# A change to a kernel

A Trainium2 kernel in Tile for eight cores. Each change is traced through the code before it is run; then its result is given, and at the end why.

## The inputs

From the reference program:

~~~python
D_MODEL = 1024
BATCH = 1
SEQ = 512
DEPTH = 1
N_META = 16
GRID_W = 64
Q_BLOCK = 128
EPS = 1e-6
A_HEADS = 8
A_HEAD_DIM = 64
A_QK_WIDTH = A_HEADS * 2 * A_HEAD_DIM
A_V_WIDTH = A_HEADS * 2 * A_HEAD_DIM
B_HEADS = 8
B_KV_HEADS = 2
B_GROUP = B_HEADS // B_KV_HEADS
B_HEAD_DIM = 128
B_Q_WIDTH = B_HEADS * B_HEAD_DIM
B_KV_WIDTH = B_KV_HEADS * B_HEAD_DIM
ROPE_THETA = 10000.0
SPLITS = (A_QK_WIDTH, A_QK_WIDTH, A_V_WIDTH, B_Q_WIDTH, B_KV_WIDTH, B_KV_WIDTH, D_MODEL, D_MODEL)
IN_WIDTH = sum(SPLITS)
N_EXPERTS = 16
EXPERT_FF = 512
CAPACITY_FACTOR = 2
kernel_name = 'hybrid_diffattn_axialgqa_ecmoe_encoder'
_drawn_inputs = setup_float32
def setup_float32(seed: int = 0) -> dict:
    key = jax.random.key(0)
    ks = jax.random.split(key, 24)
    f32 = jnp.float32
    def nrm(k, shape, scale):
        return jax.random.normal(k, shape, f32) * scale
    def gain(k, shape):
        return 1.0 + 0.02 * jax.random.normal(k, shape, f32)
    return {
        'x': nrm(ks[0], (BATCH, SEQ, D_MODEL), 1.0),
        'meta_tokens': nrm(ks[1], (N_META, D_MODEL), 1.0),
        'g_mix': gain(ks[2], (DEPTH, D_MODEL)),
        'w_in': nrm(ks[3], (DEPTH, D_MODEL, IN_WIDTH), D_MODEL ** -0.5),
        'lambda_q1': nrm(ks[4], (DEPTH, A_HEAD_DIM), 0.1),
        'lambda_k1': nrm(ks[5], (DEPTH, A_HEAD_DIM), 0.1),
        'lambda_q2': nrm(ks[6], (DEPTH, A_HEAD_DIM), 0.1),
        'lambda_k2': nrm(ks[7], (DEPTH, A_HEAD_DIM), 0.1),
        'g_subln': gain(ks[8], (DEPTH, 2 * A_HEAD_DIM)),
        'g_qnorm': gain(ks[9], (DEPTH, B_HEAD_DIM)),
        'g_knorm': gain(ks[10], (DEPTH, B_HEAD_DIM)),
        'w_branch_a': nrm(ks[11], (DEPTH, A_V_WIDTH, D_MODEL), A_V_WIDTH ** -0.5),
        'w_branch_b': nrm(ks[12], (DEPTH, B_Q_WIDTH, D_MODEL), B_Q_WIDTH ** -0.5),
        'w_out': nrm(ks[13], (DEPTH, D_MODEL, D_MODEL), D_MODEL ** -0.5),
        'g_ffn': gain(ks[14], (DEPTH, D_MODEL)),
        'w_router': nrm(ks[15], (DEPTH, D_MODEL, N_EXPERTS), D_MODEL ** -0.5),
        'w_gate': nrm(ks[16], (DEPTH, N_EXPERTS, D_MODEL, EXPERT_FF), D_MODEL ** -0.5),
        'w_up': nrm(ks[17], (DEPTH, N_EXPERTS, D_MODEL, EXPERT_FF), D_MODEL ** -0.5),
        'w_down': nrm(ks[18], (DEPTH, N_EXPERTS, EXPERT_FF, D_MODEL), EXPERT_FF ** -0.5),
        'g_final': gain(ks[19], (D_MODEL,)),
    }
def setup_float32(seed=0):
    import zlib
    import numpy as np
    out = dict(_drawn_inputs(seed))
    spreads = {}
    factors = {'g_mix': 3.076,
     'lambda_k1': 3.209,
     'lambda_q2': 3.39,
     'g_subln': 4.672,
     'g_qnorm': 8.0,
     'g_knorm': 8.0,
     'g_ffn': 4.249,
     'g_final': 2.842}
    for name, (base, spread) in spreads.items():
        noise = np.random.default_rng([zlib.crc32(name.encode()), seed]).standard_normal(out[name].shape)
        drawn = base * np.exp(spread * noise) if base else spread * noise
        out[name] = __import__('jax').numpy.asarray(drawn.astype(out[name].dtype))
    for name, factor in factors.items():
        out[name] = (out[name] * factor).astype(out[name].dtype)
    return out
def setup_inputs():
    return {k: jnp.asarray(v).astype(jnp.bfloat16) for k, v in setup_float32(0).items()}
~~~

## The kernel

This version passes the check below. Parts that the changes do not touch are left out, as marked.

~~~python
from contextlib import ExitStack
import ml_dtypes
import numpy as np
from concourse import bass, mybir
F32, F16, BF = mybir.dt.float32, mybir.dt.float16, mybir.dt.bfloat16
ACT = mybir.ActivationFunctionType
ALU = mybir.AluOpType
AX = mybir.AxisListType
GROUPS = [list(range(8))]
EPS = 1e-6
NM = 16
RS = [(i * 128, 128) for i in range(4)] + [(512, 16)]
RP = [slice(0, 128)] * 4 + [slice(96, 112)]
RC = [slice(i * 128, i * 128 + 128) for i in range(4)] + [slice(416, 544)]
ORDER = [(n.split("@")[0], [int(i) for i in n.split("@")[1].split(",")] if "@" in n else []) for n in """
sqA0 sqD0 gpsT@0 psmT@1 gmix xT0@2 sqm sqD1 xT3@0 xT2@3 xT1@4 usm1 uhi0 usm2 usm3 uhi3 ulo0 uhi2 ulo3 sqA1
ulo2 z0@3,0,2 uhi1 sqD2 sqA2 xT4@3 z1 ulo1 uhi4 xT5@5 z2 ulo4 uhi5 sqD3 sqA3 xT6@4 xT7@3 z3 ulo5 uhi6 nrm uhi7
z4 ulo6 rxG ulo7 ownA rowsT@5 z5 ru1 rb z6 ownD ru2 ownG ru3 rbT@3,5 r2 z7 rbcA zkA@4 vo zo11 zo01 zo10 qbm@5
zo00 A2sc1@1 qom A0sc1@0 A2mx1 zkB A0mx1 A2ex1@0 A0ex1@1 A1sc0@1 roG A3sc1@3 kvs lam1 A1sc1@0 ksq A1mx0 qbA@5
lam2 A3mx1 A1ex0@2 knD A1mx1 A3ex1@3 knG krope A1ex1@4 A0sc0@1 qbB lam3 A0mx0 lam4 rpG A1rc@0,1 A0ex0@5 kadd
ksp A1tr@4,2 qo A4sc0@0 gm10@3 A1teA@0 A1te4 A0rc@0,1 qsqB A4mx0 qrG A1av qsqA A0tr@4,5 qrD ge10 kT@6,7 A1oe
A4ex0@1 qnD gsT@3 A0te4@0 gm01@2 qadd qnG A0teA gsE ksA ksD A0av A2sc0@0 A4rc@0 wrG qhi kco A3sc0@3 A0oe A2mx0
gm11@3 A1sq A0sq A3mx0 ge01 A2ex0@5 qTh@5 qlo gm00@2 A3ex0@2 A2rc@1,2 ge11 qThc qTl@4 ge00 A2tr@6,7 A3rc@3,4
gzm1 qTlc A4tr@5,2 A3tr@3,0 A2te4@0 A2teA A4te4@1 gzm0 A4teA gt1 A2av A3te4@2 A4av A3teA B1sc0@2 A2oe A4oe
A2sq go1 gt0 A3av B1mx0 B2sc0@1 A4sq go0 vT@1 A3oe B2mx0 B1ex0@2 B4sc0@3 gco A3sq B3sc0@2 B1rc@3 vaA raD B4mx0
raG B2ex0@3 B0sc0@0 B3mx0 B4ex0@1 B1tr@2,3 B0mx0 B1teA@2 B3ex0@2 B1te4 B4rc@3 oaT@2 B0ex0@0 B2rc@4 B1av B3rc@0
B4tr@4,5 B2tr@6,7 oaE B1oe B0rc@3 B3tr@0,1 B4teA@2 B2te4@1 B2teA aco B0tr@2,3 B3te4@0 B4te4 B3teA B4av B2av
B0te4@2 B0teA B4oe B3av B2oe B0av B3oe B0oe obs br0@3 br1@2 bt0 bt1
""".split()]
def input_shard_spec():
    ax = ("core_a", "core_b", "hbm")
    return {
        "w_gate": (None, ax, None, None),
        "w_up": (None, ax, None, None),
        "w_down": (None, ax, None, None),
    }
def _tables():
    eye = np.zeros((128, 256), np.float32)
    eye[np.arange(128), 64 + np.arange(128)] = 1.0
    iota = np.tile(np.arange(66, dtype=np.float32), (128, 1))
    inv = 10000.0 ** (-np.arange(0, 64, 2, dtype=np.float64) / 64)
    tok = np.arange(528)
    row = np.where(tok < 512, tok // 64, 0)
    col = np.where(tok < 512, tok % 64, 0)
    ang = np.stack([row[:, None] * inv, col[:, None] * inv], 1)
    cos, sin = np.cos(ang), np.sin(ang)
    C = np.stack([cos, cos], 2).reshape(528, 128)
    S = np.stack([-sin, sin], 2).reshape(528, 128)
    def lay(a):
        o = np.zeros((128, 5, 128), np.float32)
        for i, (s, n) in enumerate(RS):
            b = 96 if i == 4 else 0
            o[b:b + n, i] = a[s:s + n]
        return o.reshape(128, 640)
    shared = np.concatenate([eye, iota, np.tile(np.eye(64, dtype=np.float32), (2, 2)), lay(C), lay(S)], 1).astype(np.float32)
    own = np.zeros((8, 66, 258), np.float32)
    for c in range(8):
# ... lines 58 to 60 left out
        own[c, :66, 256] = 1.0 - np.concatenate([16 + 64 * c + np.arange(64), 2 * c + np.arange(2)]) * 2.0 ** -23
    diag = -np.abs(np.arange(128)[:, None] - np.arange(128)[None])
    diag = np.stack([diag * 2.0 ** -(c + 1) for c in range(8)]).astype(np.float16)
    qx = np.zeros((8, 64, 528))
# ... lines 65 to 76 left out
def kernel(tc, ins, outs):
# ... lines 78 to 85 left out
    t_kx = nc.inline_tensor(kx_np, name="tab_kx")
    pid = nc.sync.partition_id()
    SY, DV, SC, GP, PE = nc.sync, nc.vector, nc.scalar, nc.gpsimd, nc.tensor
    def act(o, i, f, **k):
        return SC.activation(o, i, f, **k)
    def halves(s, n):
        r = []
        for h in range(2):
            a, b = max(s, 264 * h), min(s + n, 264 * h + 264)
            if a < b:
                r.append((h, a - 264 * h, a - s, b - a))
        return r
    with tc.sbuf_pool(name="c", bufs=1) as cp, tc.sbuf_pool(name="w", bufs=2) as wp, ExitStack() as pstack:
        def T(shape, dt, name, tag=None):
            return cp.tile(shape, dt, name=name, tag=tag or name)
        SAME = {"junk3": "junk", "junk5": "zs", "eth": "rt1", "et": "rt2", "br0": "um", "br1": "zs"}
        def W(shape, dt, tag, bufs=2):
            t = SAME.get(tag, tag)
            return wp.tile(shape, dt, name=tag, tag=t, bufs=1 if t in ("junk", "um", "zs") else bufs)
        PS = []
        slots = []
        ps = {}
        def banks(name, single, pairs):
            pstack.close()
            PS.clear()
            ps["pool"], ps["n"] = pstack.enter_context(tc.psum_pool(name=name, bufs=8, reuse_waits="tile")), (single, pairs)
        def P(shape, dt=F32):
            if not PS:
                return ps["pool"].tile(shape, dt, name="bank", tag="bank", bufs=ps["n"][0])
            return PS[0].tile(shape, dt, name="bank", offset=2048 * slots.pop(0))
        def P2():
            if not PS:
                return ps["pool"].tile([128, 2, 512], F32, name="pair", tag="pair", bufs=ps["n"][1])
            return PS[0].tile([128, 2, 512], F32, name="pair", offset=4096 * slots.pop(0))
# ... lines 120 to 132 left out
        MR = RP[4]
        w1 = T([128, 8, 1024], BF, "w1", "m0")
        def load_x(j):
            SY.dma_start(out=xt[j][:], in_=xv[:, :, j * 256:(j + 1) * 256])
# ... lines 137 to 140 left out
        for k in range(8):
            if k in (3, 5):
                load_x(k // 2 + 1)
            SY.dma_start(out=w1[:, k, 0:512].rearrange("p (g f) -> p g f", g=4),
                         in_=wv[:, k, 0:4096].rearrange("p (g f) -> p g f", g=4)[:, :, bass.ds(pid * 128, 128)])
        xmy = T([66, 1024], BF, "xmy")
        SY.dma_start(out=xmy[0:64, :], in_=ins["x"][0, bass.ds(pid * 64, 64), :])
        SY.dma_start(out=xmy[64:66, :], in_=ins["meta_tokens"][bass.ds(pid * 2, 2), :])
        qe = [T([128, 544], F16, f"qe{m}") for m in range(2)]
        ke = [T([128, 528], F16, f"ke{m}") for m in range(2)]
        for m in range(2):
            eb = 64 - 64 * m
            SY.dma_start(out=qe[m][eb:eb + 64, 0:528], in_=t_qx[bass.ds(pid, 1), :, :].rearrange("a p f -> (a p) f"))
            SY.dma_start(out=ke[m][eb:eb + 64, :], in_=t_kx[:, :])
        dg = T([128, 128], F16, "dg")
        SY.dma_start(out=dg[:], in_=t_diag[bass.ds(pid, 1), :, :].rearrange("a p f -> (a p) f"))
        wkv = T([128, 8, 512], BF, "wkv", "wd")
        for hh in range(2):
            SY.dma_start(out=wkv[:, 4 * hh:4 * hh + 4], in_=wv[:, 4 * hh:4 * hh + 4, 4096:4608])
        for g in range(2):
            SY.dma_start(out=w1[:, :, 512 + g * 128:640 + g * 128], in_=wv[:, :, bass.ds(pid * 128 + 4608 + g * 1024, 128)])
        gqk = T([128, 2, 128], BF, "gqk")
        SY.dma_start(out=gqk[:, 0, :], in_=ins["g_qnorm"][0, :].partition_broadcast(128))
        SY.dma_start(out=gqk[:, 1, :], in_=ins["g_knorm"][0, :].partition_broadcast(128))
        ropeo = T([66, 258], F32, "ropeo")
        SY.dma_start(out=ropeo[:], in_=t_own[bass.ds(pid, 1), :, :].rearrange("a p f -> (a p) f"))
        lamv = T([128, 4, 64], BF, "lamv")
        for j, n in enumerate(["lambda_q1", "lambda_k1", "lambda_q2", "lambda_k2"]):
            SY.dma_start(out=lamv[:, j, :], in_=ins[n][0, :].partition_broadcast(128))
        SY.dma_start(out=gv[8:16, :], in_=ins["g_ffn"][0, :].rearrange("(k p) -> k p", p=128))
# ... lines 171 to 178 left out
        for hf in range(2):
# ... lines 180 to 182 left out
        def piece(dst, src):
            if len(last) == 4:
                t = last.pop(0)
                i = npiece[0] % 30
                SY.dma_start(out=scr[0:1, i:i + 1], in_=t)
                npiece[0] += 1
            SY.dma_start(out=dst, in_=src)
            d = dst
            while len(d.shape) > 2:
                d = d[:, 0]
            last.append(d[0:1, 0:1])
# ... lines 194 to 200 left out
        shifted = tab[:, 0:128]
        iota = tab[:, 256:322]
        both = tab[:, 322:450]
        ropeC = rope[:, 0:640].rearrange("p (i f) -> p i f", i=5)
# ... lines 205 to 207 left out
        ET = mybir.EngineType
# ... lines 209 to 212 left out
        def warm_up(n):
            for _ in range(n):
                PE.matmul(warm[:], mrb[:, 0:128], mrb[:, 0:512], start=True, stop=True)
# ... lines 216 to 218 left out
        cm = T([64, 16], F16, "cm")
        GP.tensor_tensor(cm[:], i16[0:64, 0:16], i16[0:64, 32:48], ALU.add)
        ones = T([128, 1], F32, "ones")
        GP.memset(ones[:], 1.0)
        nhalf = T([128, 16], F32, "nhalf")
        GP.memset(nhalf[:], -0.5)
        def rsqrt(o, ssum, n, np_, cols):
            t = W([128, 16], F32, "rs_t", 4)
            DV.tensor_scalar(t[0:np_, 0:cols], ssum, 1.0 / n, EPS, ALU.mult, ALU.add)
            GP.tensor_tensor(o, t[0:np_, 0:cols], nhalf[0:np_, 0:cols], ALU.pow)
        col = {}
        def a2a(n, *prs):
            cc = col["cc"]
            for d, s in prs:
                cc.remote_dma_broadcast_einops(d, s, remote_sem=cc.sems[n], rearrange="R p S f -> S p R f")
            cc.wait_inc(cc.sems[n], 16 * len(prs), acquire=[d for d, _ in prs])
        def gather(n, *prs):
            cc = col["cc"]
            for d, s in prs:
                cc.remote_dma_broadcast_einops(d, s, remote_sem=cc.sems[n], repeat="R p f -> S p R f")
            cc.wait_inc(cc.sems[n], 16 * len(prs), acquire=[d for d, _ in prs])
        uu = T([128, 2, 8, 544], F16, "uu", "m1")
        GP.memset(uu[:, 0, :, 528:544], 0.0)
        uhi, ulo = uu[:, 0], uu[:, 1]
        O = {}
        def op(name, f, *a):
            O[name] = lambda: f(*a)
        um = {}
        def us1(ps, n):
            um[n] = W([128, 8, 66], F32, "um", 1)
            DV.tensor_tensor(um[n][:, :, 0:n], ps(), gmix[:].unsqueeze(2).broadcast_to([128, 8, n]), ALU.mult)
        def us2(hi, n):
            DV.tensor_copy(hi, um[n][:, :, 0:n])
        def us3(hi, lo, n):
            DV.tensor_tensor(lo, um[n][:, :, 0:n], hi, ALU.subtract)
        zf = []
        B_ = {}
        ssp = T([128, 5, 4], F32, "ssp")
        def xT(k):
            xp = B_["xp", k] = P([128, 512], BF)
            for i in range(4):
                PE.transpose(xp[:, i * 128:(i + 1) * 128], xt[k // 2][:, i, (k % 2) * 128:(k % 2) * 128 + 128], ibf[:])
        def u_hi(k):
            act(uhi[:, k, 0:512], B_["xp", k][:], ACT.Copy, scale=gmix[:, k:k + 1])
        def u_lo(k):
            DV.scalar_tensor_tensor(ulo[:, k, 0:512], B_["xp", k][:], gmix[:, k:k + 1], uhi[:, k, 0:512], ALU.mult, ALU.subtract)
        def sqA(j):
            for i in (1, 3):
                jk = W([128, 256], BF, "junk2")
                act(jk[:], xt[j][:, i, :], ACT.Square, accum_out=ssp[:, i, j:j + 1])
        def sqD(j):
            for i in (0, 2):
                jk = W([128, 256], BF, "junk4")
                DV.scalar_tensor_tensor(jk[:], xt[j][:, i, :], 1.0, xt[j][:, i, :], ALU.mult, ALU.mult, accum_out=ssp[:, i, j:j + 1])
        def sqm():
            junk = W([128, 1024], BF, "junk")
            act(junk[MR, :], xm[MR, :], ACT.Square, accum_out=ssp[MR, 4, 0:1])
        GP.memset(ssp[:, 4, :], 0.0)
        ssx = T([128, 6], F32, "ssx")
# ... lines 278 to 283 left out
        def rs_d(nm_, ssum, n, np_, cols):
            t = rs[nm_] = W([128, 16], F32, "rs_t", 4)
            DV.tensor_scalar(t[0:np_, 0:cols], ssum, 1.0 / n, EPS, ALU.mult, ALU.add)
        def rs_g(nm_, o, np_, cols):
            GP.tensor_tensor(o, rs[nm_][0:np_, 0:cols], nhalf[0:np_, 0:cols], ALU.pow)
        def nrm():
            DV.reduce_sum(ssx[:, 0:5], ssp[:], AX.X)
            rs_d("rx", ssx[:, 0:5], 1024, 128, 5)
        def ownA():
            junk = W([128, 1024], BF, "junk")
            act(junk[0:66, :], xmy[:], ACT.Square, accum_out=ssx[0:66, 5:6])
        def rowsT():
            pso = B_["pso"] = P([128, 8, 66], BF)
            for k in range(8):
                PE.transpose(pso[:, k, :], xmy[:, k * 128:(k + 1) * 128], ibf[0:66, 0:66])
        rbt = T([128, 2, 5], BF, "rb")
        def rb_():
            DV.tensor_copy(rbt[:, 0, :], rx[:, 0:5])
            DV.tensor_tensor(rbt[:, 1, :], rx[:, 0:5], rbt[:, 0, :], ALU.subtract)
        def rbT():
            rp = B_["rp"] = P([128, 512])
            rpm = B_["rpm"] = P([128, 16])
            for i, (s, n) in enumerate(RS):
                o = rp[:, s:s + n] if i < 4 else rpm[:]
                for x in range(2):
                    PE.matmul(o, rbt[RP[i], x, i:i + 1].broadcast_to([n, 128]), ibf[RP[i], RP[i]], start=(x == 0), stop=(x == 1))
        def rbcA():
            act(rbc[:, 0:512], B_["rp"][:], ACT.Copy)
            act(rbc[:, 512:528], B_["rpm"][:], ACT.Copy)
        gmix = T([128, 8], F32, "gmix")
        gsub8 = T([128, 1], F32, "gsub8")
        gffs = T([128, 8], F32, "gffs")
        def gpsT():
            gps = B_["gps"] = P([128, 18], BF)
            PE.transpose(gps[:, 0:8], gv[0:8, :], ibf[0:8, 0:8])
        def gsT():
            gps = B_["gps2"] = P([128, 18], BF)
            PE.transpose(gps[:, 0:17], gv[:], ibf[0:17, 0:17])
        def gsE():
            DV.tensor_scalar(gsub8[:], B_["gps2"][:, 16:17], 0.8, None, ALU.mult)
            DV.tensor_copy(gffs[:], B_["gps2"][:, 8:16])
        def psmT():
            psm = B_["psm"] = P([128, 8, 16], BF)
            for k in range(8):
                PE.transpose(psm[:, k, :], xm[MR, k * 128:(k + 1) * 128], ibf[MR, MR])
# ... lines 329 to 333 left out
            def meta():
                PE.matmul(zf[0][:, 1, 264:392], uhi[:, k, RC[4]], w1[:, k, 256:384], start=False, stop=False)
# ... lines 336 to 375 left out
        rb2 = rbc[:].rearrange("p (a f) -> p a f", a=2)
        def two(t):
            return t.rearrange("p (a f) -> p a f", a=2)
        zq = T([128, 5, 128], F32, "zq", "band")
# ... lines 380 to 382 left out
        def z_out(j, m):
            h = slice(64 * m, 64 * m + 64)
            if j:
                DV.tensor_tensor(two(ke[m][h, 0:528]), zf[1][h, :, 0:264], rb2[h], ALU.mult)
            else:
                DV.scalar_tensor_tensor(two(qe[m][h, 0:528]), zf[0][h, :, 0:264], 0.125, rb2[h], ALU.mult, ALU.mult)
        def v_out():
            act(va[MR, 4, 0, 0:128], zf[0][MR, 1, 264:392], ACT.Copy, scale=rx[MR, 4:5])
            for i in range(4):
                act(va[:, i, 0, 0:128], B_["zv"][:, i * 128:i * 128 + 128], ACT.Copy, scale=rx[:, i:i + 1])
        qz = {}
        def qb_mm(k):
            if not k:
                qz[0] = P([128, 512])
            for i in range(4):
                o = qz[0][:, i * 128:(i + 1) * 128]
                PE.matmul(o, uhi[:, k, i * 128:(i + 1) * 128], w1[:, k, 384:512], start=(k == 0 and i == 0), stop=False)
                PE.matmul(o, ulo[:, k, i * 128:(i + 1) * 128], w1[:, k, 384:512], start=False, stop=(k == 7 and i == 3))
        def qb_meta():
            qz[1] = P([128, 128])
            for k in range(8):
                PE.matmul(qz[1][:], uhi[:, k, RC[4]], w1[:, k, 384:512], start=(k == 0), stop=(k == 7))
        def q_out():
            for i in range(4):
                act(zq[:, i, :], qz[0][:, i * 128:(i + 1) * 128], ACT.Copy, scale=rx[:, i:i + 1])
# ... lines 408 to 410 left out
        def lam1():
            for x in range(2):
                jk = W([128, 256], BF, "junk4")
                DV.scalar_tensor_tensor(jk[:, 0:64], lamv[:, 2 * x, :], 1.0, lamv[:, 2 * x + 1, :], ALU.mult, ALU.mult, accum_out=ls[:, x:x + 1])
        def lam3():
            DV.tensor_tensor(nlam[:], le[:, 1:2], le[:, 0:1], ALU.subtract)
            DV.tensor_scalar(nlam[:], nlam[:], -0.2, None, ALU.add)
# ... lines 418 to 421 left out
        def ropetab(oC, oS, iC, iS, g, n, cnt):
            GP.tensor_tensor(oC, iC, g.unsqueeze(1).broadcast_to([n, cnt, 128]), ALU.mult)
            v = "p i (b h f) -> p i b h f"
            for h in range(2):
                so = oS.rearrange(v, b=2, h=2)[:, :, :, h, :]
                si = iS.rearrange(v, b=2, h=2)[:, :, :, h, :]
                sg = g.rearrange("p (b h f) -> p b h f", b=2, h=2)[:, :, 1 - h, :]
                for b in range(2):
                    GP.tensor_tensor(so[:, :, b, :], si[:, :, b, :], sg[:, b, :].unsqueeze(1).broadcast_to([n, cnt, 32]), ALU.mult)
# ... lines 431 to 436 left out
        def sl(i):
            return slice(RS[i][0], RS[i][0] + RS[i][1])
        qk_hi = T([128, 5, 128], F16, "qk_hi")
        qk_lo = T([128, 5, 128], F16, "qk_lo")
        def scores(sr, i, pairs, diag):
            n = RS[i][1]
            dh = [p[0] for p in halves(*RS[i])] if diag and i < 4 else []
            for x, (a, b) in enumerate(pairs):
                fin = x == len(pairs) - 1
                for h in range(2):
                    PE.matmul(sr[0:n, h, 0:264], a[:, sl(i)], b[:, 264 * h:264 * h + 264], start=(x == 0), stop=fin and h not in dh)
            if diag and i < 4:
                for h, c, o, l in halves(*RS[i]):
                    PE.matmul(sr[:, h, c:c + l], i16[:], dg[:, o:o + l], start=False, stop=True)
# ... lines 451 to 453 left out
        def oaT():
            pst = B_["oat"] = P([128, 8, 66], F16)
            for i, (s, n) in enumerate(RS):
                o = pst[:, 2 * i:2 * i + 2, 0:64] if i < 4 else pst[:, :, 64:66]
                PE.transpose(o, oa[0:n, i, :], i16[0:n, 0:n])
        def zk_mm(k, x):
            if not k and not x:
                B_["zk"] = P([128, 512])
            zk = B_["zk"]
            if x:
                PE.matmul(zk[0:66, 0:256], uo[:, 1, k, :], wkv[:, k, 0:256], start=False, stop=(k == 7))
            else:
                PE.matmul(zk[0:66, :], uo[:, 0, k, :], wkv[:, k, :], start=(k == 0), stop=False)
        gsend = T([128, 8, 2, 66], F16, "gsend")
        gz = {}
        def gate_mm(j, h):
            gz[j, h] = P([128, 264])
            for k in range(8):
                PE.matmul(gz[j, h][:], w1[:, k, 512 + j * 128:640 + j * 128], uhi[:, k, h * 264:(h + 1) * 264], start=(k == 0), stop=(k == 7))
        zs = {}
        def gate_ev(j, h):
            if j not in zs:
                zs[j] = T([128, 528], F32, f"zs{j}", ("gsend2", "uall")[j])
            act(zs[j][:, h * 264:h * 264 + 264], gz[j, h][:], ACT.Copy)
        def gate_out(j):
            z = zs[j]
            GP.tensor_scalar(gsend[:, :, j, 0:64], z[:, 0:512].rearrange("p (s f) -> p s f", s=8), 0.5, 0.5, ALU.mult, ALU.add)
            GP.tensor_scalar(gsend[:, :, j, 64:66], z[:, 512:528].rearrange("p (s f) -> p s f", s=8), 0.5, 0.5, ALU.mult, ALU.add)
        ssa = T([128, 5], F32, "ssa")
        GP.memset(ssa[:], 1.0)
# ... lines 484 to 495 left out
        class Stage:
            def __init__(self, i, rows, m, scale):
                self.i, self.r, self.m, self.scale = i, rows, m, scale
                self.sr, self.nb, self.p, self.l, self.d, self.w = {}, {}, {}, {}, {}, None
            def mx(self, x=0):
                r = self.r
                self.nb[x] = W([128, 1], F32, "nbx", 6)
                if self.scale is None:
                    mx = W([128, 1], F32, "mx", 6)
                    DV.reduce_max(mx[r, :], self.sr[x][r, :, 0:264], AX.XY)
                    DV.tensor_scalar(self.nb[x][r, :], mx[r, :], rq[r, self.i:self.i + 1], -1.0, ALU.mult, ALU.mult)
                else:
                    DV.reduce_max(self.nb[x][r, :], self.sr[x][r, :, 0:264], AX.XY, negate=True)
            def ex(self, x=0):
                r = self.r
                p = self.p[x] = ptiles[slots.pop(0)]
                if not self.l:
                    self.lt = W([128, 2], F32, "l", 8)
                l = self.l[x] = self.lt[:, x:x + 1]
                sc = rq[r, self.i:self.i + 1] if self.scale is None else self.scale
                act(two(p[r, 0:528]), self.sr[x][r, :, 0:264], ACT.Exp, scale=sc, bias=self.nb[x][r, :], accum_out=l[r, :])
            def rc(self, x=0):
                r, m = self.r, self.m
                n = len(self.l)
                rl = W([128, 2], F32, "rl", 6)
                DV.reciprocal(rl[r, 0:n], self.lt[r, 0:n])
                for x in sorted(self.l):
                    base, f = self.norm(x)
                    d = self.d[x] = dtiles[slots.pop(0)]
                    if f is None:
                        DV.tensor_scalar(d[r, 0:m], base, rl[r, x:x + 1], None, ALU.mult)
                    else:
                        DV.tensor_scalar(d[r, 0:m], base, rl[r, x:x + 1], f, ALU.mult, ALU.mult)
            def tr(self):
                r, m = self.r, self.m
                self.pt = P([128, 4, 128])
                self.o = P([128, 2, 128])
                for j in (4, 0, 1, 2, 3):
                    t = self.pt[:, j, 0:m] if j < 4 else self.o[:, 1, 0:m]
                    for n, x in enumerate(sorted(self.p)):
                        PE.matmul(t, self.p[x][r, RC[j]], self.d[x][r, 0:m], start=(n == 0), stop=(n == len(self.p) - 1))
            def wt(self):
                if self.w is None:
                    self.w = wtiles[slots.pop(0)]
                return self.w
            def te4(self):
                DV.tensor_copy(self.wt()[MR, 4, 0:self.m], self.o[MR, 1, 0:self.m])
            def teA(self):
                act(self.wt()[:, 0:4, 0:self.m], self.pt[:, :, 0:self.m], ACT.Copy)
        class StageA(Stage):
            def __init__(self, i):
                super().__init__(i, slice(0, 128 if i < 4 else 64), RS[i][1], 1.0)
            def sc(self, x=0):
                sr = self.sr[x] = P2()
                if self.i < 4:
                    scores(sr, self.i, [(qe[x], ke[x])], True)
                else:
                    for m in range(2):
                        for h in range(2):
                            PE.matmul(sr[32 * m:32 * m + 32, h, 0:264], qe[m][:, 512:544], ke[m][:, 264 * h:264 * h + 264], start=True, stop=True)
            def norm(self, x):
                return (i16[:], nlam[:] if x else None) if self.i < 4 else (cm[:], nsel[:])
            def av(self):
                n = self.m
                for j, (_, nj) in enumerate(RS):
                    PE.matmul(self.o[0:n, 0, :], self.w[:, j, 0:n], va[:, j, 0, :], start=(j == 0), stop=(j == 4))
            def oe(self):
                n, i = self.m, self.i
                DV.tensor_copy(t0[0:n, i, :], self.o[0:n, 0, :])
            def sq(self):
                n, i = self.m, self.i
                jk = W([128, 256], BF, "junk2")
                act(jk[0:n, 0:128], t0[0:n, i, :], ACT.Square, accum_out=ssa[0:n, i:i + 1])
        class StageB(Stage):
            def __init__(self, i):
                super().__init__(i, RP[i], RS[i][1], None)
            def sc(self, x=0):
                sr = self.sr[0] = P2()
                for x, (a, b) in enumerate(((qkT["hi"], khi), (qkT["lo"], khi), (qkT["hi"], klo))):
                    for h in range(2):
                        PE.matmul(sr[:, h, 0:264], a[:, RC[self.i]], b[:, 264 * h:264 * h + 264], start=(x == 0), stop=(x == 2))
            def norm(self, x):
                return i16[self.r, self.r], None
            def av(self):
                for j, (_, nj) in enumerate(RS):
                    PE.matmul(self.o[:, 0, 0:self.m], va[:, j, 1, :], self.w[:, j, 0:self.m], start=(j == 0), stop=(j == 4))
            def oe(self):
                i = self.i
                o = self.o[:, 0, 0:self.m]
                if i < 4:
                    DV.tensor_copy(obs[:, 2 * i:2 * i + 2, 0:64], o.rearrange("p (s f) -> p s f", s=2))
                else:
                    DV.tensor_copy(obs[:, :, 64:66], o.rearrange("p (s f) -> p s f", s=8))
# ... lines 589 to 593 left out
        def k_sq():
            z = B_["zk"][0:66, 0:256]
            jk = W([128, 256], BF, "junk2")
            for j in range(2):
                act(jk[0:66, 0:128], z[:, j * 128:(j + 1) * 128], ACT.Square, accum_out=kss[0:66, j:j + 1])
        def kvs_():
            act(kvs[:, :, 2, :], B_["zk"][0:66, 256:512].rearrange("p (a f) -> p a f", a=2), ACT.Copy, scale=rx[0:66, 5:6])
        op("knD", lambda: DV.tensor_scalar(krs[0:66, :], kss[0:66, :], r2[0:66, 5:6], EPS, ALU.mult, ALU.add))
        op("knG", lambda: GP.tensor_tensor(krq[0:66, :], krs[0:66, :], nhalf[0:66, 0:2], ALU.pow))
        def k_rope():
            z = B_["zk"][0:66, 0:256]
            t1 = kz["t1"] = W([128, 2, 128], F32, "rt1")
            t2 = W([128, 2, 128], F32, "rt2")
            DV.tensor_tensor(t1[0:66], z.rearrange("p (j f) -> p j f", j=2), goC[:, 0, :].unsqueeze(1).broadcast_to([66, 2, 128]), ALU.mult)
            v = "p j (b h f) -> p j b h f"
            for h in range(2):
                tv = goS[:, 0, :].rearrange("p (b h f) -> p b h f", b=2, h=2)[:, :, h, :].unsqueeze(1).broadcast_to([66, 2, 2, 32])
                zv = z.rearrange("p (j b h f) -> p j b h f", j=2, b=2, h=2)[:, :, :, 1 - h, :]
                DV.tensor_tensor(t2[0:66].rearrange(v, b=2, h=2)[:, :, :, h, :], zv, tv, ALU.mult)
            kz["t2"] = t2
        def k_add():
            t1, t2 = kz["t1"], kz["t2"]
            DV.tensor_tensor(t1[0:66], t1[0:66], t2[0:66], ALU.add)
        def k_split():
            rq2 = T([128, 2], F32, "rqk2")
            DV.tensor_scalar(rq2[0:66, :], krq[0:66, :], rx[0:66, 5:6], None, ALU.mult)
            for j in range(2):
                t = kz["t1"][0:66, j, :]
                DV.tensor_scalar(kvs[:, j, 0, :], t, rq2[0:66, j:j + 1], None, ALU.mult)
                DV.scalar_tensor_tensor(kvs[:, j, 1, :], t, rq2[0:66, j:j + 1], kvs[:, j, 0, :], ALU.mult, ALU.subtract)
        ksend = T([128, 3, 8, 66], F16, "ksend")
# ... lines 625 to 627 left out
        def kT():
            kps = B_["kps"] = [P([128, 3, 66], F16), P([128, 3, 66], F16)]
            for g in range(2):
                for x in range(3):
                    PE.transpose(kps[g][:, x, :], kvs[:, g, x, :], i16[0:66, 0:66])
        def ks(g):
            sv = B_["kps"][g][:].unsqueeze(2).broadcast_to([128, 3, 4, 66])
            if g:
                DV.tensor_copy(ksend[:, :, 4 * g:4 * g + 4, :], sv)
            else:
                act(ksend[:, :, 4 * g:4 * g + 4, :], sv, ACT.Copy)
        ssq = T([128, 5], F32, "ssq")
        rq = T([128, 5], F32, "rq")
        def q_sq(*r):
            for i in r:
                jk = W([128, 256], BF, "junk2")
                act(jk[:, 0:128], zq[:, i, :], ACT.Square, accum_out=ssq[:, i:i + 1])
        def q_ropeD():
            v = "p i (b h f) -> p (i b) h f"
            for h in range(2):
                g = gS[:].rearrange(v, b=2, h=2)[:, :, h, :]
                DV.tensor_tensor(g, g, zq[:].rearrange(v, b=2, h=2)[:, :, 1 - h, :], ALU.mult)
        def qnG():
            rs_g("q", rq[:], 128, 5)
            GP.tensor_scalar(rq[:], rq[:], 128 ** -0.5, None, ALU.mult)
        qkT = {n: T([128, 544], F16, f"qkT{n}") for n in ("hi", "lo")}
        for t in qkT.values():
            GP.memset(t[:, 528:544], 0.0)
        def q_T(nm_, src):
            pst = B_["q" + nm_] = P([128, 528], F16)
            for i, (s, n) in enumerate(RS):
                PE.transpose(pst[:, s:s + n], src[RP[i], i, :], i16[RP[i], RP[i]])
        def q_Tc(nm_):
            DV.tensor_copy(qkT[nm_][:, 0:528], B_["q" + nm_][:])
        khi, klo, vT = (kr[:, x].rearrange("p r f -> p (r f)") for x in range(3))
        def v_T():
            vps = B_["vps"] = P([128, 5, 128], F16)
            for i, (s, n) in enumerate(RS):
                PE.transpose(vps[:, i, :], krp[:, 1056 + RC[i].start:1056 + RC[i].stop], i16[:])
        def v_A():
            act(va[:, 0:4, 1, :], B_["vps"][:, 0:4, :], ACT.Copy)
            act(va[MR, 4, 1, :], B_["vps"][MR, 4, :], ACT.Copy)
        A = [StageA(i) for i in range(5)]
        B = [StageB(i) for i in range(5)]
        for t, L in (("A", A), ("B", B)):
            for i in range(5):
                for x in range(2 if t == "A" and i < 4 else 1):
                    for f in ("sc", "mx", "ex"):
                        op(f"{t}{i}{f}{x}", getattr(L[i], f), x)
# ... lines 677 to 696 left out
        for j in range(2):
# ... lines 698 to 702 left out
            op(f"go{j}", gate_out, j)
        op("gco", lambda: a2a(1, (grecv[:], gsend[:].rearrange("p s a f -> p s (a f)"))))
        op("qbA", lambda: [qb_mm(k) for k in range(4)])
        op("qbB", lambda: [qb_mm(k) for k in range(4, 8)])
        op("qbm", qb_meta)
        op("qo", q_out)
        op("qom", lambda: act(zq[MR, 4, :], qz[1][MR, :], ACT.Copy, scale=rx[MR, 4:5]))
        op("qrG", lambda: GP.tensor_tensor(gC[:], gC[:], zq[:], ALU.mult))
        op("qrD", q_ropeD)
# ... lines 712 to 714 left out
        op("qnG", qnG)
        op("qadd", lambda: DV.tensor_tensor(gC[:], gC[:], gS[:], ALU.add))
        op("qhi", lambda: act(qk_hi[:], gC[:], ACT.Copy))
        op("qlo", lambda: DV.tensor_tensor(qk_lo[:], gC[:], qk_hi[:], ALU.subtract))
        op("qTh", q_T, "hi", qk_hi)
# ... lines 720 to 723 left out
        wrg = T([128, 8, 16], F32, "wrg")
        op("wrG", lambda: GP.tensor_tensor(wrg[:], wr[:], gffs[:].unsqueeze(2).broadcast_to([128, 8, 16]), ALU.mult))
        op("raD", rs_d, "ra", ssa[:], 128, 128, 5)
        def raG():
            rs_g("ra", rra[:], 128, 5)
            GP.tensor_tensor(oa[:], t0[:], rra[:].unsqueeze(2).broadcast_to([128, 5, 128]), ALU.mult)
        op("raG", raG)
        op("oaT", oaT)
        op("oaE", lambda: act(oas[:], B_["oat"][:], ACT.Copy, scale=gsub8[:]))
        op("aco", lambda: a2a(2, (oar[:], oas[:])))
        obr = T([128, 8, 66], F16, "ob_r")
# ... lines 735 to 737 left out
        def br_mm(hf, wt, src):
            y = B_["y", hf] = P([128, 4, 66])
            for m in range(4):
                mm = hf * 4 + m
                for h in range(8):
                    PE.matmul(y[:, m, :], wt[:, h, mm * 128:(mm + 1) * 128], src[:, h, :], start=(h == 0), stop=(h == 7))
        def br_ev(a, hf):
            if a not in bt:
                bt[a] = W([128, 2, 4, 66], F32, f"br{a}", 1)
            DV.tensor_tensor(bt[a][:, hf], B_["y", hf][:], gr[:, hf * 4:hf * 4 + 4, a, :], ALU.mult)
        for hf in range(2):
            op(f"br{hf}", br_mm, hf, wa, oar)
            op(f"bt{hf}", br_ev, 0, hf)
        assert sorted(n for n, _ in ORDER) == sorted(O)
        with tc.collective(replica_groups=GROUPS, shared_outs=[kr[:, 0], kr[:, 1], kr[:, 2], grecv[:], oar[:], obr[:]], sems=4) as col["cc"]:
            for name, given in ORDER:
                slots[:] = given
                O[name]()
                assert not slots, name
        wg = T([128, 2, 8, 512], BF, "wg", "m0")
        wu = T([128, 2, 8, 512], BF, "wu", "m1")
        wd = T([128, 2, 4, 1024], BF, "wd")
        def expert_load(e, after):
            for t, K in ((wg, 8), (wu, 8), (wd, 4)):
                for hh in range(2):
                    GP.tensor_copy(t[0:1, e, hh * K // 2, 0:1], after)
            for t, n, K in ((wg, "w_gate", 8), (wu, "w_up", 8), (wd, "w_down", 4)):
                for hh in range(2):
                    SY.dma_start(out=t[:, e, hh * K // 2:(hh + 1) * K // 2], in_=ins[n][0, e, hh * K * 64:(hh + 1) * K * 64, :].rearrange("(k p) f -> p k f", p=128))
        expert_load(0, obr[0:1, 0, 0:1])
        gfin = T([128, 512], BF, "gfin", "rbc")
        for hf in range(2):
            SY.dma_start(out=gfin[64 * hf:64 * hf + 64, :], in_=ins["g_final"][512 * hf:512 * hf + 512].partition_broadcast(64))
        banks("ps2", 6, 1)
        mT = T([128, 8, 66], F16, "mT")
        for hf in range(2):
            br_mm(hf, wb, obr)
            br_ev(1, hf)
            DV.tensor_tensor(mT[:, hf * 4:hf * 4 + 4, :], bt[0][:, hf], bt[1][:, hf], ALU.add)
        def keep_warm(n):
            wp_ = P([128, 512])
            for _ in range(n):
                PE.matmul(wp_[:], i16[:], mrb[:, 0:512], start=True, stop=True)
        ar = T([66, 8, 4], F32, "ar")
        uall = T([128, 8, 512], F16, "uall")
        csr = T([128, 2, 8, 8, 64], BF, "csr", "wb")
        orecv = T([128, 8, 512], BF, "orecv", "wa")
        DTS = [0, 1, 4, 5, 2, 6, 3, 7]
        PC = [0, 0, 2, 3, 1, 1, 2, 4]
        col["cc"] = ctl.enter_context(tc.collective(replica_groups=GROUPS, shared_outs=[ar[:], uall[:]] + [csr[:, 1, dt] for dt in range(8)] + [orecv[64 * x:64 * x + 64] for x in range(2)], sems=9))
        hT = T([128, 8, 66], F32, "hT", "band")
        h2 = T([128, 8, 66], F32, "h2", "gsend")
        hp = [P([128, 4, 66]) for _ in range(2)]
        for kk in range(2):
            for hf in range(2):
                for d4 in range(4):
                    dt = hf * 4 + d4
                    o = hp[hf][:, d4, :]
                    if kk == 0:
                        PE.matmul(o, xmy[:, dt * 128:(dt + 1) * 128], ibf[0:66, 0:66], start=(d4 == 0), stop=False)
                    for k in range(4 * kk, 4 * kk + 4):
                        PE.matmul(o, wo[:, k, dt * 128:(dt + 1) * 128], mT[:, k, :], start=False, stop=(d4 == 3 and k == 7))
        for hf in range(2):
            q = slice(hf * 4, hf * 4 + 4)
            DV.tensor_copy(hT[:, q, :], hp[hf][:])
            act(h2[:, q, :], hT[:, q, :], ACT.Square)
        lg = P([66, 16])
        sst = P([128, 2])
        hr = P([128, 512])
        for hf in range(2):
            for k in range(4 * hf, 4 * hf + 4):
                PE.matmul(lg[:], hT[:, k, :], wrg[:, k, :], start=(k == 0), stop=(k == 7))
            for k in range(4 * hf, 4 * hf + 4):
                PE.matmul(sst[0:66, 0:1], h2[:, k, :], ones[:], start=(k == 0), stop=(k == 7))
        for hf in range(2):
            for d4 in range(4):
                PE.transpose(hr[64 * hf:64 * hf + 64, d4 * 128:(d4 + 1) * 128], hT[:, hf * 4 + d4, 0:64], ident)
        lmx = T([66, 1], F32, "lmx")
        DV.reduce_max(lmx[:], lg[:], AX.X, negate=True)
        rh = T([66, 1], F32, "rh")
        rsqrt(rh[:], sst[0:66, 0:1], 1024, 66, 1)
        PE.matmul(sst[:, 1:2], both[0:64, :], rh[0:64, :], start=True, stop=True)
        nb = T([66, 1], F32, "nb")
        DV.tensor_tensor(nb[:], lmx[:], rh[:], ALU.mult)
        ex = T([66, 16], F32, "ex")
        es = T([66, 1], F32, "es")
        act(ex[:], lg[:], ACT.Exp, scale=rh[:], bias=nb[:], accum_out=es[:])
        hs = T([128, 512], F32, "hs", "rope")
        act(hs[:], hr[:], ACT.Copy)
        asend = T([66, 8, 4], F32, "asend")
        rs_ = T([66, 1], F32, "rs_")
        DV.reciprocal(rs_[:], es[:])
        DV.tensor_scalar(asend[:, :, 2:4], ex[:].rearrange("p (s e) -> p s e", e=2), rs_[:], None, ALU.mult)
        DV.tensor_scalar(asend[:, :, 0:2], asend[:, :, 2:4], ropeo[:, 256:257], None, ALU.mult)
        a2a(0, (ar[:], asend[:]))
        rh2 = T([128, 1], F32, "rh2")
        DV.tensor_copy(rh2[:], sst[:, 1:2])
        u16 = T([128, 512], F16, "u16", "x0")
        DV.scalar_tensor_tensor(u16[:], hs[:], rh2[:], gff[:], ALU.mult, ALU.mult)
        gather(1, (uall[:], u16[:]))
        expert_load(1, ar[0:1, 0, 0:1])
        keep_warm(7)
        cpq = P([128, 8])
        PE.matmul(cpq[:], ident[0:64, :], ar[0:64, :, 0], start=True, stop=False)
        PE.matmul(cpq[:], shifted[0:64, :], ar[0:64, :, 1], start=False, stop=True)
        bp = P2()
        for hf in range(2):
            for r in range(4):
                for e in range(2):
                    PE.matmul(bp[64 * e:64 * e + 64, hf, r * 66:r * 66 + 66], ar[:, hf * 4 + r, e:e + 1].broadcast_to([66, 64]), ident[0:66, 0:66], start=True, stop=True)
        colr = T([128, 8], F32, "col")
        DV.tensor_copy(colr[:, 0:4], cpq[:, 0:4])
        DV.tensor_scalar(colr[:, 4:8], cpq[:, 4:8], -1.0, None, ALU.mult)
        abc = T([128, 528], F32, "abc", "gsend2")
        act(two(abc[:]), bp[:, :, 0:264], ACT.Copy)
        keep_warm(15)
        rk = T([128, 8], F32, "rk")
        for r in range(4):
            jk = W([128, 528], BF, "junk3")
            DV.tensor_scalar(jk[:], abc[:], colr[:, r:r + 1], None, ALU.is_gt, ALU.add, accum_out=rk[:, r:r + 1])
            jk = W([128, 528], BF, "junk5")
            act(two(jk[:]), bp[:, :, 0:264], ACT.Sign, bias=colr[:, r + 4:r + 5], accum_out=rk[:, r + 4:r + 5])
        DV.tensor_scalar(rk[:, 4:8], rk[:, 4:8], 0.5, 263.5, ALU.mult, ALU.add)
        rt = P([128, 2, 8])
        for h in range(2):
            for e in range(2):
                PE.matmul(rt[64 * h:64 * h + 64, e, :], ident[:, e * 64:e * 64 + 64], rk[:], start=True, stop=True)
        rts = T([128, 2, 8], F32, "rts")
        DV.tensor_copy(rts[:], rt[:])
        keep_warm(2)
        S = T([128, 8, 2, 66], F16, "S")
        Sw = T([64, 8, 2, 66], F16, "Sw")
        for q in range(4):
            rr = slice(2 * q, 2 * q + 2)
            DV.tensor_tensor(S[:, rr], iota.unsqueeze(1).unsqueeze(1).broadcast_to([128, 2, 2, 66]),
                             rts[:, :, rr].rearrange("p e r -> p r e").unsqueeze(3).broadcast_to([128, 2, 2, 66]), ALU.is_equal)
        for e in range(2):
            GP.tensor_tensor(Sw[:, :, e, :], S[0:64, :, e, :], ar[0:64, :, 2 + e].unsqueeze(2).broadcast_to([64, 8, 66]), ALU.mult)
        xs = T([128, 8, 132], F16, "xs", "grecv")
        xp = [[P([128, 2, 132]) for _ in range(2)] for _ in range(2)]
        for r in range(8):
            for g in range(2):
                for x in range(2):
                    d4 = 2 * g + x
                    for hf in range(2):
                        h = slice(64 * hf, 64 * hf + 64)
                        PE.matmul(xp[g][hf][:, x, :], uall[h, r, d4 * 128:d4 * 128 + 128], S[h, r].rearrange("p e f -> p (e f)"), start=(r == 0 and x == 0), stop=(r == 7 and x == 1))
        for g in range(2):
            act(xs[:, 2 * g:2 * g + 2, :], xp[g][0][:], ACT.Copy)
            DV.tensor_copy(xs[:, 4 + 2 * g:6 + 2 * g, :], xp[g][1][:])
        swT = T([66, 2, 512], F16, "swT", "x4")
        hids = []
        KO = [0, 1, 4, 5, 2, 3, 6, 7]
        for e in range(2):
            gu = [P([128, 264]) for _ in range(2)]
            for a, wt in enumerate((wg, wu)):
                for f in range(4):
                    for k in KO:
                        PE.matmul(gu[a][:, f * 66:f * 66 + 66], wt[:, e, k, f * 128:(f + 1) * 128], xs[:, k, e * 66:(e + 1) * 66], start=(k == 0), stop=(k == 7))
            th = W([128, 264], F32, "eth")
            act(th[:], gu[0][:], ACT.Tanh, scale=0.5)
            t = W([128, 264], F32, "et")
            DV.scalar_tensor_tensor(t[:], th[:], 1.0, gu[0][:], ALU.add, ALU.mult)
            hid = W([128, 4, 66], BF, "hid")
            DV.scalar_tensor_tensor(hid[:].rearrange("p f c -> p (f c)"), t[:], 0.5, gu[1][:], ALU.mult, ALU.mult)
            hids.append(hid)
            sp = P([66, 512], F16)
            for r in range(8):
                PE.transpose(sp[:, r * 64:(r + 1) * 64], Sw[:, r, e, :], i16[0:64, 0:64])
            DV.tensor_copy(swT[:, e, :], sp[:])
        ys = []
        for e in range(2):
            hid = hids[e]
            y = T([66, 1024], BF, f"y{e}", f"x{e + 2}")
            for hf in range(2):
                yp = P([66, 512])
                for f in range(4):
                    PE.matmul(yp[:], hid[:, f, :], wd[:, e, f, hf * 512:hf * 512 + 512], start=(f == 0), stop=(f == 3))
                if hf == 0:
                    act(y[:, 0:512], yp[:], ACT.Copy)
                else:
                    DV.tensor_copy(y[:, 512:1024], yp[:])
            ys.append(y)
        hn = T([128, 512], F32, "hn", "gS")
        hg = T([128, 512], F32, "hg", "gC")
        ssf = T([128, 3], F32, "ssf")
        FP = [(0, 2), (2, 1), (3, 1)]
        fp = [P([128, n * 128]) for _, n in FP]
        cc = col["cc"]
        for n, dt in enumerate(DTS):
            co = P([128, 512])
            for e in range(2):
                PE.matmul(co[:], ys[e][:, dt * 128:(dt + 1) * 128], swT[:, e, :], start=(e == 0), stop=(e == 1))
            v = co[:].rearrange("p (s f) -> p s f", s=8)
            if n % 2:
                act(csr[:, 0, dt], v, ACT.Copy)
            else:
                DV.tensor_copy(csr[:, 0, dt], v)
            cc.remote_dma_broadcast_einops(csr[:, 1, dt], csr[:, 0, dt], remote_sem=cc.sems[2 + PC[dt]], rearrange="R p S f -> S p R f")
        for n in range(5):
            mine = [dt for dt in range(8) if PC[dt] == n]
            cc.wait_inc(cc.sems[2 + n], 16 * len(mine), acquire=[csr[:, 1, dt] for dt in mine])
        jk = W([128, 1024], BF, "junk")
        for j, (d0, n) in enumerate(FP):
            c = slice(d0 * 128, (d0 + n) * 128)
            for dt in DTS:
                if d0 <= dt % 4 < d0 + n:
                    o = fp[j][64 * (dt // 4):64 * (dt // 4) + 64, (dt % 4 - d0) * 128:(dt % 4 - d0) * 128 + 128]
                    for r in range(8):
                        PE.matmul(o, csr[:, 1, dt, r, :], ibf[:], start=(r == 0), stop=(r == 7))
            DV.tensor_tensor(hn[:, c], fp[j][:], hs[:, c], ALU.add)
            act(jk[:, c], hn[:, c], ACT.Square, accum_out=ssf[:, j:j + 1])
            if j != 1:
                c = slice(0, 256) if not j else slice(256, 512)
                DV.tensor_tensor(hg[:, c], hn[:, c], gfin[:, c], ALU.mult)
        sfp = P([128, 1])
        for j in range(3):
            PE.matmul(sfp[:], both, ssf[:, j:j + 1], start=(j == 0), stop=(j == 2))
        rf = T([128, 1], F32, "rf")
        rsqrt(rf[:], sfp[:], 1024, 128, 1)
        osend = T([128, 512], BF, "osend", "x1")
        DV.tensor_scalar(osend[:, 0:256], hg[:, 0:256], rf[:], None, ALU.mult)
        act(osend[:, 256:512], hg[:, 256:512], ACT.Copy, scale=rf[:])
        hs_ = [slice(64 * hf, 64 * hf + 64) for hf in range(2)]
        for x, h in enumerate(hs_):
            cc.remote_dma_broadcast_einops(orecv[h], osend[h], remote_sem=cc.sems[7 + x], repeat="R p f -> S p R f")
        for x, h in enumerate(hs_):
            cc.wait_inc(cc.sems[7 + x], 16, acquire=[orecv[h]])
        for x, h in enumerate(hs_):
            SY.dma_start(out=out[0, :, x * 512:x * 512 + 512].rearrange("(r p) d -> p r d", p=64), in_=orecv[h])
        ctl.close()
~~~

## The check

Each version is built for the chip and then run in the instruction-level simulator with its race detector on. The run must end, and the outputs must be finite and agree with the reference within bounds. A version can fail by a data race, a semaphore race, a deadlock, NaN or inf, wrong values, a read of memory that it has not written, or a refusal by the build. The simulator fills memory that was never written with NaN and refuses most reads of bytes that still belong to an earlier tile. Tile gives a tile its slot at its first write; tiles of one tag take their slots in the order in which the code first writes them, while other ready work may be reordered; a deadlock over slots is found when the kernel is built.

## Change 1, to the kernel above

~~~diff
--- before.py
+++ after.py
@@ -2,6 +2,7 @@
 import ml_dtypes
 import numpy as np
 from concourse import bass, mybir
+from concourse.libnrt import PhysicalAddress, get_dma_mask_from_physical, logical_to_physical_core_id
 F32, F16, BF = mybir.dt.float32, mybir.dt.float16, mybir.dt.bfloat16
 ACT = mybir.ActivationFunctionType
 ALU = mybir.AluOpType
@@ -959,10 +960,17 @@
         DV.tensor_scalar(osend[:, 0:256], hg[:, 0:256], rf[:], None, ALU.mult)
         act(osend[:, 256:512], hg[:, 256:512], ACT.Copy, scale=rf[:])
         hs_ = [slice(64 * hf, 64 * hf + 64) for hf in range(2)]
-        for x, h in enumerate(hs_):
-            cc.remote_dma_broadcast_einops(orecv[h], osend[h], remote_sem=cc.sems[7 + x], repeat="R p f -> S p R f")
-        for x, h in enumerate(hs_):
-            cc.wait_inc(cc.sems[7 + x], 16, acquire=[orecv[h]])
+        for arm in tc.SwitchCoreId([mybir.EngineType.Pool], n=256):
+            r = arm.logical % 8
+            chip = [logical_to_physical_core_id(arm.logical - r + i, arm.node_id_4, trn_type="TRN2") for i in range(8)]
+            pa = PhysicalAddress.from_phys(chip[0], node_id=arm.node_id_4)
+            for x, h in enumerate(hs_):
+                cc.remote_dma(orecv[h, r, :], osend[h], remote_sem=cc.sems[7 + x], pid=pa.pnc, routing_id=pa.rid,
+                              dma_engine_mask=get_dma_mask_from_physical(chip[r], chip[0]))
+            if r == 0:
+                n = sum(bin(get_dma_mask_from_physical(c, chip[0])).count("1") for c in chip)
+                for x, h in enumerate(hs_):
+                    cc.wait_inc(cc.sems[7 + x], n, acquire=[orecv[h]])
         for x, h in enumerate(hs_):
             SY.dma_start(out=out[0, :, x * 512:x * 512 + 512].rearrange("(r p) d -> p r d", p=64), in_=orecv[h])
         ctl.close()
~~~

### Trace

1. Hunks in order.
   - Import hunk: adds `PhysicalAddress`, `get_dma_mask_from_physical` and `logical_to_physical_core_id`. No memory is touched.
   - Last hunk: replaces two broadcasts of `osend[h]` into `orecv[h]`, and two waits of 16 on `cc.sems[7]` and `cc.sems[8]`, with a per-core switch on Pool. Each arm sends two remote DMAs to one core, and only arms with `r == 0` wait. The two `SY.dma_start` lines that read `orecv[h]` and write `out` are unchanged and sit outside the switch.

2. Names and shapes.
   - `orecv` is `T([128, 8, 512], BF, "orecv", "wa")` and `osend` is `[128, 512]` BF. For x=0, `orecv[0:64, r, :]` is [64, 512] and `osend[0:64]` is [64, 512]. For x=1 both take partitions 64 to 127. The shapes and dtypes agree.
   - `r` is `arm.logical % 8`: 0 for logical 0, 3 for logical 131, 7 for logical 255. The slot index therefore stays inside the 8 of the middle dimension.
   - The old pattern `"R p f -> S p R f"` put sender R at middle index R, so core 0 receives the same layout as before.
   - `chip` lists physical ids for logical `arm.logical - r` to `arm.logical - r + 7`: 128 to 135 for logical 131. `chip[0]` is the target and `chip[r]` the sender. The loop names `n`, `r` and `x` overwrite earlier Python names, but no later printed line needs the old values.

3. Semaphore counts. Does the receiver's wait match the increments?
   - The replaced waits were 16 per semaphore for eight senders.
   - The new wait is `n = sum(bin(get_dma_mask_from_physical(c, chip[0])).count("1") for c in chip)`, and each sender passes that same function's mask for its own pair as `dma_engine_mask`.
   - If each engine named in a mask posts one increment, core 0 receives exactly n on `sems[7]` and n on `sems[8]`. The Trainium skill's DMA page describes completion as each participating engine's last descriptor making a strongly ordered +1 write, so the full total means that all eight slots have landed. How the remote call counts a partial mask is not printed.
   - `sems=9` gives indices 0 to 8. Index 0 serves `ar`, 1 serves `uall`, 2 to 6 serve `csr`, and 7 and 8 serve this exchange. On core 0 nothing else increments 7 or 8, so no foreign increment can satisfy the wait.

4. Sender side. Is `osend` complete before the sends?
   - `DV.tensor_scalar(osend[:, 0:256], ...)` and `act(osend[:, 256:512], ...)` write all 512 columns of both halves.
   - The sends read `osend[h]` as a tile operand inside the switch, so Tile's tracked dependency puts both writers first.
   - `osend` has tag `x1`, and no later printed tile takes that tag. Nothing overwrites it while a transfer is in flight.

5. Is the target ready on core 0?
   - `orecv` shares tag `wa` with the branch weights, which `br_mm` read through `wa` in `br0` and `br1`.
   - The second collective is entered with `[orecv[64 * x:64 * x + 64] for x in range(2)]` in `shared_outs`, after those reads, and earlier exchanges `a2a(0, ...)`, `gather(1, ...)` and the `csr` sends already cross all eight cores.
   - By the time a peer computes its `osend`, it has consumed core 0's `csr` block, which core 0 sends long after its `wa` reads. An early write into live weights is therefore excluded by that data chain.

6. Core 0 from start to end. Arm r=0 sends its own slot 0 to itself, then waits for n on `sems[7]` with `acquire=[orecv[0:64]]` and for n on `sems[8]` with `acquire=[orecv[64:128]]`. The two output DMAs follow with all eight slots filled. Core 0's `out` is right on these lines.

7. Cores 1 to 7, with r=3 as the middle trip. Who writes `orecv` there before the first read?
   - Core 3 runs its arm: two sends with destination `pa.pnc`, which is `chip[0]`, not core 3.
   - `if r == 0:` is false, so no wait and no acquire exist in that arm.
   - The other cores also target `chip[0]` only: core 0's arm sends to itself and core 7's arm sends to core 0. No send in any of the eight arms names core 3 as destination.
   - In the removed code the broadcast delivered every sender's slot to every core, and each core waited 16 on 7 and 8. Both went together, so nothing replaces the data on core 3.

8. The reader on core 3. The remaining lines are `for x, h in enumerate(hs_): SY.dma_start(out=out[0, :, x * 512:x * 512 + 512].rearrange("(r p) d -> p r d", p=64), in_=orecv[h])`.
   - They are not under `r == 0` and not inside the switch, so every core runs them. They read all 64 × 8 × 512 elements of each half.
   - On cores 1 to 7 none of these bytes was written under the name `orecv`. The slot underneath was `wa`, so the bytes are the old branch weights or have been given up without a new write.
   - The check refuses most reads of bytes that still belong to an earlier tile and fills never-written bytes with NaN. Could a line between entry and read fill `orecv` locally? The printed tail contains no `memset`, copy or DMA with `orecv` as output. The read therefore meets bytes without valid contents.

9. Could it hang first? Cores 1 to 7 wait on nothing new, and core 0's waits are fed by eight sends that depend only on the earlier exchanges. No cycle appears. Whether the closing of the collective demands an acquire on every core is not printed.

10. Could the fault be masked? If only core 0's `out` were compared, its values would agree, but the read on cores 1 to 7 still happens in the simulator. Passing would need both that comparison and a tracker that counts the acquire in one arm as a write on all cores. If stale weights were read without refusal and compared, the result would be finite wrong values instead.

11. Weighing. Counts, shapes, sender readiness and core 0's result all close. What stays open is the unconditional output DMA on seven cores whose `orecv` no send fills, and it occurs on every schedule. The forecast is a refused read of bytes that `orecv` never received, ahead of wrong values. The remaining doubt is how per-core contents are tracked and compared.

Verdict before the run: it reads memory that it has not written, or goes out of bounds (chance of passing: 33 in 100).

### Result

The version read memory that it had not written, or went out of bounds.

~~~text
concourse.bass_interp.WorkerFailure: Worker process crashed during simulation: 2 (exit code 1), 3 (exit code 1), 4 (exit code 1), 5 (exit code 1), 6 (exit code 1), 8 (exit code 1)
Worker 2 raised RuntimeError: Attempt to read data for sbuf tensor orecv_1324 (id: 186) accessed memory that's potentially conflicting with
- wa_171 (line 101, id: 30)
(The other workers' errors are in this exception's `raised`, and on stderr.)
~~~

## Trying a fix

Steps 7 and 8 found it: the unconditional `SY.dma_start` reads `orecv_1324` (id 186) where no send arrived, so workers 2 to 6 and 8 crashed; worker 2 names `wa_171` (line 101, id 30), the slot's earlier owner. The output copy must run only where `r == 0`.

~~~diff
--- before.py
+++ after.py
@@ -972,5 +972,5 @@
                 for x, h in enumerate(hs_):
                     cc.wait_inc(cc.sems[7 + x], n, acquire=[orecv[h]])
-        for x, h in enumerate(hs_):
-            SY.dma_start(out=out[0, :, x * 512:x * 512 + 512].rearrange("(r p) d -> p r d", p=64), in_=orecv[h])
+                for x, h in enumerate(hs_):
+                    GP.dma_start(out=out[0, :, x * 512:x * 512 + 512].rearrange("(r p) d -> p r d", p=64), in_=orecv[h])
         ctl.close()
~~~

Only core 0 now reads `orecv`, inside the arm whose declared count n covers all eight slots. The copy is issued by `GP`, since the switch names only Pool, and it casts nothing. Cores 1 to 7 leave `out` unwritten, which fails if the check compares or tests every core's output. A second risk is an ordinary DMA inside a switch arm. The change's design suggests that core 0's output is the one taken, so passing is somewhat likelier than failing. Chance of passing: 62 in 100.

The patched version was refused by the build.

~~~text
(Matmult: I-1430)Source Kernel "test_kernel:timed_kernel"File "kernel.py",line 815 [INTERNAL_ERROR] [NCC_IBIR151] PSUM partition on transpose matrix multiplication outputs must be 0, got partition 64 instead! - Please open a support ticket at https:/issues/new. You may also be able to obtain more information using the 'XLA_IR_DEBUG' and 'XLA_HLO_DEBUG' environment variables.
~~~

### A second try, on top of the first

The first try gives no sign that its cause was wrong: another refusal, by the build, now shows. Partition 64 is the start of a transpose output. Line 815 likely is `PE.transpose(hr[64 * hf:64 * hf + 64, ...], ..., ident)`: at hf=1 its output starts at 64 * 1 = 64. It is the only printed transpose whose output starts above 0. Neither the change nor the first patch touches it, and the printed text does not show why the kernel above was built with it. A repair can produce the same transpose by another instruction. `PE.matmul` of the same slice against `ident` computes in.T @ identity with the same shapes, and `bp[64 * e:64 * e + 64, ...]` already takes matmuls at partition 64.

~~~diff
--- before.py
+++ after.py
@@ -813,5 +813,5 @@
         for hf in range(2):
             for d4 in range(4):
-                PE.transpose(hr[64 * hf:64 * hf + 64, d4 * 128:(d4 + 1) * 128], hT[:, hf * 4 + d4, 0:64], ident)
+                PE.matmul(hr[64 * hf:64 * hf + 64, d4 * 128:(d4 + 1) * 128], hT[:, hf * 4 + d4, 0:64], ident, start=True, stop=True)
         lmx = T([66, 1], F32, "lmx")
         DV.reduce_max(lmx[:], lg[:], AX.X, negate=True)
~~~

Each matmul writes [64, 128] in F32 and closes its own group, so clearing the bank's written-bits harms nothing: no later matmul adds to these columns. The values are the same, as each sum holds one product with 1.0. No tile is added. The risks left are a further refusal by the build, for instance of the copy inside the arm, and a comparison of `out` on cores 1 to 7, which stays unwritten. Chance of passing: 66 in 100.

The patched version passed the check.

The run confirms both parts: core 0's copy inside the arm passes, and the refusal at partition 64 is gone. The first try's "must run only where `r == 0`" is too strong: sending every slot to every core would cure it too. That line 815 is the transpose was inferred, and the run supports it. The patch cures the fault; it gives up `out` on seven cores and the copy's issue from `SY`. It was not run on a chip.

## Why change 1 failed

The rule that decides the first fault is that most reads of an earlier tile's bytes are refused, this DMA's among them; it comes from the message and the stated check. Before the change the broadcast protected these lines: it pushed every sender's slot to every core, with 16 per semaphore. The new count is only declared, in the `r == 0` arm. The join pads the other arms up to it, so on cores 1 to 7 the copy after the switch is released without any data having arrived.

The second fault has its own rule, given by the build's message: the refused transpose's output in PSUM has to start at partition 0. A plain matmul may start at 64, as the passing run shows. The change did not touch that transpose, and what made the build refuse it here is not shown.

On a chip, not run, the code of change 1 has seven cores store old weight bytes to their `out`; core 0's would be right if step 3's mask count holds.

The trace in hindsight. The forecast was right. Steps 7 and 8 decided it.

Step 1 is false in "only arms with `r == 0` wait": `wait_inc` makes no arm wait, and only those arms declare a count. Step 6 is false in "then waits for n": `wait_inc` as called here executes nothing; the two output DMAs wait. Step 9 is false in "Cores 1 to 7 wait on nothing new": their output DMAs, after the join, wait for the arms' largest count, which the join pads. Its finding of no hang still holds.

The result settles one doubt of step 10: one arm's acquire does not count as a write on all cores. On the other, the patched version passed although cores 1 to 7 write nothing to `out`, so the check does not need their output. That pass also bears out step 3's engine-mask count in the simulator. The trace named no second fault; the refused transpose, which showed only after the first patch, lies outside the lines it read.

To carry over. When an exchange that filled a buffer on every core is narrowed to one receiver, check each unconditional reader of that buffer on the other cores; a count padded at the join releases the reader but brings no data.
